# A change to a kernel

A Trainium2 kernel in Tile for eight cores. Each change is traced through the code before it is run; then its result is given, and at the end why.

## The inputs

From the reference program:

~~~python
D_MODEL = 1024
BATCH = 1
SEQ = 1024
DEPTH = 1
M_HEADS = 4
M_QK = 128
M_V = 256
M_CHUNK = 128
A_HEADS = 8
A_DH = 64
A_DV = 2 * A_DH
Q_BLOCK = 128
ROPE_THETA = 10000.0
D_FF = 2816
CONV_W = 3
EPS = 1e-6
M_QK_W = M_HEADS * M_QK
M_V_W = M_HEADS * M_V
N_GATE = 4 * M_HEADS
A_QK_W = A_HEADS * 2 * A_DH
A_V_W = A_HEADS * A_DV
SPLITS = (M_QK_W, M_QK_W, M_V_W, M_V_W, N_GATE, A_QK_W, A_QK_W, A_V_W, D_MODEL, D_MODEL)
D_IN = sum(SPLITS)
kernel_name = "hybrid_mlstm_diffattn_convffn_encoder"
_first_inputs = setup_float32
_narrow_inputs = setup_float32
~~~

The reference program's inputs, by name, type and shape, before any split over the cores:

~~~text
x: bfloat16 [1, 1024, 1024]
norm1: bfloat16 [1, 1024]
w_in: bfloat16 [1, 1024, 8208]
gate_bias: bfloat16 [1, 16]
m_out_norm: bfloat16 [1, 1024]
q_norm: bfloat16 [1, 64]
k_norm: bfloat16 [1, 64]
lam_q1: bfloat16 [1, 64]
lam_k1: bfloat16 [1, 64]
lam_q2: bfloat16 [1, 64]
lam_k2: bfloat16 [1, 64]
a_out_norm: bfloat16 [1, 128]
p_a: bfloat16 [1, 1024, 1024]
p_b: bfloat16 [1, 1024, 1024]
w_o: bfloat16 [1, 1024, 1024]
norm2: bfloat16 [1, 1024]
w_up: bfloat16 [1, 1024, 5632]
conv_w: bfloat16 [1, 3, 1, 5632]
conv_b: bfloat16 [1, 5632]
w_down: bfloat16 [1, 2816, 1024]
~~~

## The kernel

This version passes the check below.

~~~python
import math
import ml_dtypes
import numpy as np
import concourse.bass as bass
from concourse import mybir
from concourse.libnrt import (
    PhysicalAddress,
    get_dma_mask_from_physical,
    logical_to_physical_core_id,
)
from concourse.kernels.custom_comms.mesh import (
    tile_mesh_allgather_device,
    tile_mesh_alltoall_device,
)
BF = mybir.dt.bfloat16
F16 = mybir.dt.float16
F32 = mybir.dt.float32
I32 = mybir.dt.int32
AF = mybir.ActivationFunctionType
ALU = mybir.AluOpType
AX = mybir.AxisListType
G8 = [list(range(8))]
EPS = 1e-6
LAM0 = 0.8 - 0.6 * math.exp(-0.3 * 0)
NODE = 128
def _plan(slot):
    phys = [logical_to_physical_core_id(lg, slot, trn_type="TRN2") for lg in range(NODE)]
    res = {}
    for lg in range(NODE):
        first = lg - lg % 8
        masks = [get_dma_mask_from_physical(phys[first + r], phys[first]) for r in range(8)]
        total = sum(bin(m).count("1") for m in masks)
        res[phys[lg]] = (lg % 8, phys[first], masks[lg % 8], total)
    return [res[p] for p in range(NODE)]
def input_shard_spec():
    return {}
def _consts():
    ident = np.eye(128, dtype=np.float32)
    s = np.arange(128)[:, None]
    l = np.arange(128)[None, :]
    mask = np.concatenate([np.where(s <= l, 0.0, -1e30), np.where(s >= l, 0.0, -1e30)], axis=1)
    sel = np.zeros((128, 8, 128), np.float32)
    for c in range(8):
        for b in (0, 32, 64):
            sel[b + c, c, :] = 1.0
    com = np.concatenate([ident, mask, sel.reshape(128, 1024)], axis=1).astype(ml_dtypes.bfloat16)
    cpc = np.zeros((8, 128, 14), np.float32)
    for p in range(8):
        cpc[p, :, p // 2] = 1.0
        cpc[p, :, 4 + 2 * (p // 2)] = 1.0
        cpc[p, :, 5 + 2 * (p // 2)] = 1.0
        cpc[p, :, 12] = 0.0 if p == 0 else 1.0
        cpc[p, :, 13] = 0.0 if p == 7 else 1.0
    pos = np.arange(1024, dtype=np.float32)
    inv = (np.float32(10000.0) ** (-np.arange(0, 64, 2, dtype=np.float32) / np.float32(64))).astype(np.float32)
    ang = pos[:, None] * inv[None, :]
    cs = np.concatenate([np.cos(ang), np.sin(ang)], axis=1).astype(np.float32)
    return ident, com, cpc, cs
def kernel(tc, ins, outs):
    nc = tc.nc
    V, S, P, T = nc.vector, nc.scalar, nc.gpsimd, nc.tensor
    sy = nc.sync
    id_np, com_np, cpc_np, cs_np = _consts()
    id_d = nc.inline_tensor(id_np, name="k_id")
    com_d = nc.inline_tensor(com_np, name="k_com")
    cpc_d = nc.inline_tensor(cpc_np.reshape(8 * 128, 14), name="k_cpc")
    cs_d = nc.inline_tensor(cs_np, name="k_cs")
    x = ins["x"][0]
    w_in = ins["w_in"][0]
    out = outs[0][0]
    pid = sy.partition_id()
    p128 = pid * 128
    h128 = (pid // 2) * 128
    def rsqrt(pool, xin, n, tag, iters=2):
        p = xin.shape[0]
        ii = pool.tile([p, n], I32, name=tag + "_i")
        y = pool.tile([p, n], F32, name=tag + "_y")
        a = pool.tile([p, n], F32, name=tag + "_a")
        V.tensor_scalar(ii[:], xin.bitcast(I32), 1, None, ALU.logical_shift_right)
        V.tensor_scalar(y[:].bitcast(I32), ii[:], -1.0, 1597463007.0, ALU.mult, ALU.add)
        for _ in range(iters):
            V.tensor_tensor(a[:], y[:], y[:], ALU.mult)
            V.scalar_tensor_tensor(a[:], a[:], -0.5, xin, ALU.mult, ALU.mult)
            V.scalar_tensor_tensor(y[:], a[:], 1.5, y[:], ALU.add, ALU.mult)
        return y
    def kp(ap):
        return ap.rearrange("(k p) c -> p k c", p=128)
    KB = 1024
    nbytes = lambda sh, dt: -(-int(np.prod(sh[1:])) * (2 if dt in (BF, F16) else 4) // 32) * 32
    with tc.sbuf_pool(name="cst", bufs=1) as C, \
         tc.sbuf_pool(name="sml", bufs=1) as A, \
         tc.sbuf_pool(name="rot", bufs=2) as R, \
         tc.sbuf_pool(name="big", bufs=1, reuse_waits="tile") as M, \
         tc.psum_pool(name="psM", bufs=3, reuse_waits="tile") as PM, \
         tc.psum_pool(name="psC", bufs=1, reuse_waits="tile") as PC, \
         tc.psum_pool(name="psT", bufs=2, reuse_waits="tile") as PT, \
         tc.psum_pool(name="ps1", bufs=2, reuse_waits="tile") as P1:
        class Region:
            def __init__(self, lo):
                self.o = lo
            def __call__(self, shape, dt, name):
                t = M.tile(shape, dt, name=name, offset=self.o)
                self.o += nbytes(shape, dt)
                return t
        at = lambda off, shape, dt, name: M.tile(shape, dt, name=name, offset=off)
        O_PA, O_PB, O_WO, O_G0, O_G1 = 0, 16 * KB, 32 * KB, 48 * KB, 66 * KB
        O_G2 = 84 * KB + 512
        O_ML = O_G2 + 18 * KB + 512
        O_AT = O_ML + 38 * KB + 640 + 32
        O_TM = O_AT + 34 * KB + 128
        comb = C.tile([128, 384], BF, name="comb")
        identf_t = C.tile([128, 128], F32, name="identf")
        cpc = C.tile([128, 14], F32, name="cpc")
        identh = C.tile([128, 128], F16, name="identh")
        onesb = C.tile([128, 128], BF, name="onesb")
        n12 = C.tile([128, 17], F32, name="n12")
        vt = C.tile([128, 4, 44], F32, name="vt")
        xTo = C.tile([128, 8, 130], BF, name="xTo")
        hTa = C.tile([128, 8, 130], BF, name="hTa")
        hTb = C.tile([128, 8, 130], BF, name="hTb")
        tg = C.tile([128, 8, 260], BF, name="tg")
        identf = identf_t[:]
        identb = comb[:, 0:128]
        maskn = comb[:, 128:384]
        vb = A.tile([128, 528], BF, name="vb")
        nraw = A.tile([17, 128], BF, name="nraw")
        pm = lambda shape=(128, 512), dt=F32: PM.tile(list(shape), dt, name="pm")
        p1_ = lambda shape=(128, 512), dt=F32: P1.tile(list(shape), dt, name="p1")
        pc_ = lambda shape=(128, 512), dt=F32: PC.tile(list(shape), dt, name="pc")
        pt_ = lambda shape=(128, 512), dt=F32: PT.tile(list(shape), dt, name="pt")
        xr = at(O_PA, [128, 8, 1024], BF, "xr")
        xnT = at(O_G1, [128, 8, 1024], F16, "xnT")
        rw = Region(O_G2)
        Wm = rw([128, 8, 16], BF, "Wm")
        Wa = rw([128, 8, 512], BF, "Wa")
        Wb = rw([128, 8, 384], BF, "Wb")
        Wg = rw([128, 8, 256], BF, "Wg")
        ml = Region(O_ML)
        qkv = ml([128, 8, 385], BF, "qkv")
        o_qT = ml.o
        qT = ml([128, 1024], BF, "qT")
        kT = ml([128, 1024], BF, "kT")
        ml.o += 32
        ha = at(o_qT, [128, 8, 128], BF, "ha")
        sba = at(o_qT + 2 * KB, [128, 8, 130], BF, "sba")
        mog = ml([128, 8, 128], BF, "mog")
        Cb = ml([128, 2, 8, 129], BF, "Cb")
        o_hh = ml.o
        kw = ml([128, 2, 8, 128], BF, "kw")
        hh = at(o_hh, [128, 8, 128], F32, "hh")
        o_gr = ml.o
        gr = ml([8, 4, 128], F32, "gr")
        t1, t2, bb, ee, MM, mu = [ml([8, 2, 128], F32, n) for n in ("t1", "t2", "bb", "ee", "MM", "mu")]
        o_rows = ml.o
        rows = ml([8, 4, 2, 128], F32, "rows")
        spr = [ml([8, 2, 128], F32, f"spr{i}") for i in range(3)]
        NM, ES, IW = [ml([72, 2, 128], BF, n) for n in ("NM", "ES", "IW")]
        selb = ml([72, 8, 128], BF, "selb")
        assert ml.o <= O_AT, ml.o
        ra = Region(O_AT)
        o_pT0 = ra.o
        Ct = ra([128, 8, 2, 64], F16, "Ct")
        St = ra([128, 8, 2, 64], F16, "St")
        qkr = ra([128, 8, 256], F16, "qkr")
        o_cs = ra.o
        cs = ra([128, 8, 64], F32, "cs")
        sbb = ra([128, 8, 130], BF, "sbb")
        o_pT1 = ra.o
        rA = ra([128, 16, 2, 64], F16, "rA")
        rB = ra([128, 16, 2, 64], F16, "rB")
        va = ra([128, 8, 130], F16, "va")
        qTc = [ra([128, 1024], F16, f"qTc{i}") for i in range(2)]
        kTc = [ra([128, 1024], F16, f"kTc{i}") for i in range(2)]
        oo = ra([128, 8, 128], F32, "oo")
        assert ra.o <= O_TM, (ra.o, O_TM)
        tgt = at(O_PB, [128, 8, 256], BF, "tgt")
        sbg = at(O_TM, [128, 8, 260], BF, "sbg")
        def xload(c):
            sy.dma_start(out=xr[:, c, :], in_=x[c * 128:(c + 1) * 128, :])
        def wload(dst, col):
            sy.dma_start(out=dst, in_=kp(w_in[:, bass.ds(col, 128)]))
        def bload(o, n, ap):
            sy.dma_start(out=vb[:, o:o + n], in_=ap.unsqueeze(0).to_broadcast([128, n]))
        sy.dma_start(out=comb[:], in_=com_d[:, 0:384])
        xload(0)
        sy.dma_start(out=nraw[0:8, :], in_=ins["norm1"][0].rearrange("(j p) -> j p", p=128))
        sy.dma_start(out=nraw[8:16, :], in_=ins["norm2"][0].rearrange("(j p) -> j p", p=128))
        sy.dma_start(out=nraw[16:17, :], in_=ins["a_out_norm"][0].unsqueeze(0))
        for c in range(1, 8):
            xload(c)
        sy.dma_start(out=Wm[:], in_=kp(w_in[:, 3072:3088]))
        for i in range(3):
            wload(Wb[:, :, i * 128:(i + 1) * 128], p128 + 3088 + 1024 * i)
        wload(Wa[:, :, 0:128], h128)
        wload(Wa[:, :, 128:256], h128 + 512)
        wload(Wa[:, :, 256:384], p128 + 1024)
        wload(Wa[:, :, 384:512], p128 + 2048)
        bload(0, 16, ins["gate_bias"][0])
        sy.dma_start(out=cpc[:], in_=cpc_d[bass.ds(p128, 128), :])
        sy.dma_start(out=identf_t[:], in_=id_d[:, :])
        sy.dma_start(out=cs[:], in_=cs_d[:, :].rearrange("(c p) f -> p c f", p=128))
        bload(16, 128, ins["m_out_norm"][0, bass.ds(p128, 128)])
        sy.dma_start(out=selb[:], in_=com_d[0:72, 384:1408].rearrange("p (c l) -> p c l", c=8))
        bload(144, 64, ins["q_norm"][0])
        bload(208, 64, ins["k_norm"][0])
        for i, nm in enumerate(("lam_q1", "lam_k1", "lam_q2", "lam_k2")):
            bload(272 + 64 * i, 64, ins[nm][0])
        wload(Wg[:, :, 0:128], p128 + 6160)
        wload(Wg[:, :, 128:256], p128 + 7184)
        wup = ins["w_up"][0]
        wdn = ins["w_down"][0]
        groups = [(g * 3, min(3, 22 - g * 3)) for g in range(8)]
        G = {}
        def gload(g, off):
            b0, n = groups[g]
            wua = at(off, [128, 8, 2, n * 128], BF, f"wua{g}")
            wd = at(off + n * 4 * KB, [128, n, 1024], BF, f"wd{g}")
            ld = sy.dma_start(out=wua[:, :, 1, :], in_=kp(wup[:, 2816 + b0 * 128:2816 + (b0 + n) * 128]))
            sy.dma_start(out=wua[:, :, 0, :], in_=kp(wup[:, b0 * 128:(b0 + n) * 128]))
            sy.dma_start(out=wd[:], in_=wdn[b0 * 128:(b0 + n) * 128, :].rearrange("(k p) c -> p k c", p=128))
            G[g] = (wua, wd)
            return ld
        V.tensor_copy(identh[:], identb)
        V.memset(onesb[:], 1.0)
        pn = pm((128, 1024), BF)
        T.transpose(pn[:, 0:17], nraw[:], identb[0:17, 0:17])
        V.tensor_copy(n12[:], pn[:, 0:17])
        anT = C.tile([128, 1], F32, name="anT")
        V.tensor_scalar(anT[:], n12[:, 16:17], 1.0 - LAM0, None, ALU.mult)
        ss = A.tile([128, 8], F32, name="ss")
        px = [f((128, 1024), BF) for f in (pm, pt_, pm, pt_, pm, p1_, pc_, p1_)]
        for c in range(8):
            jk = at(O_AT + (c % 2) * 2 * KB, [128, 1024], BF, f"jx{c}")
            if c in (1, 3, 5):
                V.tensor_tensor_reduce(out=jk[:], in0=xr[:, c, :], in1=xr[:, c, :], scale=1.0, scalar=0.0,
                                       op0=ALU.mult, op1=ALU.add, accum_out=ss[:, c:c + 1])
            else:
                S.activation(jk[:], xr[:, c, :], AF.Square, accum_out=ss[:, c:c + 1])
            for j in range(8):
                T.transpose(px[j][:, c * 128:(c + 1) * 128], xr[:, c, j * 128:(j + 1) * 128], identb)
        for j in range(8):
            if j in (2, 5, 7):
                S.activation(xnT[:, j, :], px[j][:], AF.Copy, scale=n12[:, j:j + 1])
            else:
                V.tensor_scalar(xnT[:, j, :], px[j][:], n12[:, j:j + 1], None, ALU.mult)
        V.tensor_scalar(ss[:], ss[:], 1.0 / 1024, EPS, ALU.mult, ALU.add)
        rx = rsqrt(A, ss[:], 8, "rx")
        rxh = A.tile([128, 8], F32, name="rxh")
        V.tensor_scalar(rxh[:], rx[:], 0.5, None, ALU.mult)
        wo = at(O_WO, [128, 8, 1024], BF, "wo")
        pa = at(O_PA, [128, 8, 1024], BF, "pa")
        pb = at(O_PB, [128, 8, 1024], BF, "pb")
        gload(0, O_G0)
        sy.dma_start(out=wo[:], in_=kp(ins["w_o"][0]))
        sy.dma_start(out=pa[:], in_=kp(ins["p_a"][0]))
        def xc(k, c):
            return xnT[:, k, c * 128:(c + 1) * 128]
        def attn_tables():
            for qk in range(2):
                g = A.tile([128, 64], F32, name=f"g{qk}")
                P.tensor_scalar(g[:], vb[:, 144 + 64 * qk:208 + 64 * qk], 0.125 if qk == 0 else 1.0, None, ALU.mult)
                ng = A.tile([128, 32], F32, name=f"ng{qk}")
                P.tensor_scalar(ng[:], g[:, 32:64], -1.0, None, ALU.mult)
                b8 = lambda ap: ap.unsqueeze(1).to_broadcast([128, 8, 32])
                P.tensor_tensor(Ct[:, :, qk, 0:32], cs[:, :, 0:32], b8(g[:, 0:32]), ALU.mult)
                P.tensor_tensor(Ct[:, :, qk, 32:64], cs[:, :, 0:32], b8(g[:, 32:64]), ALU.mult)
                P.tensor_tensor(St[:, :, qk, 0:32], cs[:, :, 32:64], b8(ng[:]), ALU.mult)
                P.tensor_tensor(St[:, :, qk, 32:64], cs[:, :, 32:64], b8(g[:, 0:32]), ALU.mult)
        pmg = pc_()
        for c in range(8):
            for k in range(8):
                T.matmul(pmg[:, c * 16:(c + 1) * 16], lhsT=xc(k, c), rhs=Wm[:, k, :], start=(k == 0), stop=(k == 7))
        gt = A.tile([128, 8, 16], F32, name="gt")
        V.tensor_tensor(gt[:], pmg[:, 0:128].rearrange("p (c g) -> p c g", c=8),
                        rx[:].unsqueeze(2).to_broadcast([128, 8, 16]), ALU.mult)
        V.tensor_tensor(gt[:], gt[:], vb[:, 0:16].unsqueeze(1).to_broadcast([128, 8, 16]), ALU.add)
        gt4 = gt[:].rearrange("p c (t h) -> p (c t) h", h=4)
        V.tensor_tensor(gt4, gt4, cpc[:, 0:4].unsqueeze(1).to_broadcast([128, 32, 4]), ALU.mult)
        g4 = A.tile([128, 8, 4], F32, name="g4")
        V.tensor_reduce(g4[:].rearrange("p c t -> p (c t)"), gt4, AX.X, ALU.add)
        P.memset(qkv[:, :, 384:385], 1.0)
        v1 = qkv[:, :, 256:385]
        def proj_m(c):
            ps = pm()
            for k in range(8):
                T.matmul(ps[:], lhsT=xc(k, c), rhs=Wa[:, k, :], start=(k == 0), stop=(k == 7))
            S.activation(qkv[:, c, 0:384], ps[:, 0:384], AF.Copy, scale=rx[:, c:c + 1])
            S.activation(mog[:, c, :], ps[:, 384:512], AF.Tanh, scale=rxh[:, c:c + 1])
        pg = pc_()
        for t in range(4):
            T.matmul(pg[0:8, t * 128:(t + 1) * 128], lhsT=g4[:, :, t], rhs=identf, start=True, stop=True)
        V.tensor_copy(gr[:].rearrange("p a b -> p (a b)"), pg[0:8, :])
        ig = gr[:].rearrange("p (d t) l -> p d t l", t=2)[:, :, 0, :]
        fg = gr[:].rearrange("p (d t) l -> p d t l", t=2)[:, :, 1, :]
        V.tensor_scalar(t1[:], fg, -1.0, None, ALU.mult)
        V.tensor_tensor(t1[:], t1[:], fg, ALU.min)
        S.activation(t1[:], t1[:], AF.Exp)
        S.activation(t1[:], t1[:], AF.Ln, bias=1.0)
        V.tensor_scalar(t2[:], fg, 0.0, None, ALU.min)
        V.tensor_tensor(t2[:], t2[:], t1[:], ALU.subtract)
        for d in range(2):
            o = slice(None) if d == 0 else slice(None, None, -1)
            V.tensor_tensor_scan(bb[:, d, o], t2[:, d, o], t2[:, d, o], 0.0, ALU.add, ALU.bypass)
        V.tensor_tensor(ee[:], ig, bb[:], ALU.subtract)
        for d in range(2):
            o = slice(None) if d == 0 else slice(None, None, -1)
            V.tensor_tensor_scan(MM[:, d, o], ee[:, d, o], ee[:, d, o], -3e38, ALU.max, ALU.bypass)
        lasts = A.tile([8, 4], F32, name="lasts")
        for d, e in ((0, 127), (1, 0)):
            V.tensor_copy(lasts[:, 2 * d:2 * d + 1], bb[:, d, e:e + 1])
            V.tensor_copy(lasts[:, 2 * d + 1:2 * d + 2], MM[:, d, e:e + 1])
        pl = pc_()
        for q in range(4):
            T.matmul(pl[0:1, q * 8:q * 8 + 8], lhsT=lasts[:, q:q + 1], rhs=identf[0:8, 0:8], start=True, stop=True)
        lr = A.tile([1, 4, 8], F32, name="lr")
        V.tensor_copy(lr[:].rearrange("p a b -> p (a b)"), pl[0:1, 0:32])
        mp = A.tile([1, 2, 10], F32, name="mp")
        V.memset(mp[:], 0.0)
        V.tensor_tensor_scan(mp[:, 0, 1:9], lr[:, 1, :], lr[:, 0, :], 0.0, ALU.max, ALU.add)
        V.tensor_tensor_scan(mp[:, 1, 7::-1], lr[:, 3, ::-1], lr[:, 2, ::-1], 0.0, ALU.max, ALU.add)
        pl2 = pc_()
        T.matmul(pl2[0:8, 0:1], lhsT=mp[:, 0, 0:8], rhs=identf[0:1, 0:1], start=True, stop=True)
        T.matmul(pl2[0:8, 1:2], lhsT=mp[:, 1, 1:9], rhs=identf[0:1, 0:1], start=True, stop=True)
        mpc = A.tile([8, 2], F32, name="mpc")
        V.tensor_copy(mpc[:], pl2[0:8, 0:2])
        nkap = A.tile([8, 2], F32, name="nkap")
        for d, e in ((0, 127), (1, 0)):
            V.tensor_scalar(mu[:, d, :], MM[:, d, :], mpc[:, d:d + 1], None, ALU.max)
            V.tensor_scalar(nkap[:, d:d + 1], mu[:, d, e:e + 1], -1.0, None, ALU.mult)
        dec = A.tile([8, 2], F32, name="dec")
        V.tensor_tensor(dec[:], mpc[:], nkap[:], ALU.add)
        S.activation(dec[:], dec[:], AF.Exp)
        for d in range(2):
            S.activation(rows[:, 0, d, :], ee[:, d, :], AF.Exp, bias=nkap[:, d:d + 1])
            S.activation(rows[:, 1, d, :], mu[:, d, :], AF.Exp, bias=mpc[:, d:d + 1], scale=-1.0)
        V.tensor_tensor(t1[:], bb[:], mu[:], ALU.add)
        V.tensor_scalar(t1[:], t1[:], -80.0, None, ALU.max)
        S.activation(rows[:, 2, :, :], t1[:], AF.Exp, scale=-1.0)
        V.tensor_scalar(rows[:, 3, :, :], mu[:], -1.0, None, ALU.mult)
        def split3(src, t, r):
            P.memset(t[:], 0.0)
            V.tensor_copy(t[0:8], src)
            V.tensor_tensor(r[:], src, t[0:8], ALU.subtract)
            V.tensor_copy(t[32:40], r[:])
            V.tensor_tensor(r[:], r[:], t[32:40], ALU.subtract)
            V.tensor_copy(t[64:72], r[:])
        split3(rows[:, 3, :, :], NM, spr[0])
        split3(ee[:], ES, spr[1])
        split3(rows[:, 1, :, :], IW, spr[2])
        pcx = pc_()
        for qi, q in enumerate((0, 2)):
            for d in range(2):
                o = (qi * 2 + d) * 8
                T.matmul(pcx[:, o:o + 8], lhsT=rows[:, q, d, :], rhs=identf[0:8, 0:8], start=True, stop=True)
        ddec = A.tile([8, 2, 8], F32, name="ddec")
        ones8 = at(o_qT, [8, 128], F32, "ones8")
        V.memset(ones8[:], 1.0)
        for d in range(2):
            V.tensor_scalar(ddec[:, d, :], identf[0:8, 0:8], dec[:, d:d + 1], None, ALU.mult)
            T.matmul(pcx[:, 32 + d * 8:40 + d * 8], lhsT=ones8[:], rhs=ddec[:, d, :], start=True, stop=True)
        cols = A.tile([128, 6, 8], F32, name="cols")
        V.tensor_copy(cols[:].rearrange("p a b -> p (a b)"), pcx[:, 0:48])
        wk = lambda d, c: cols[:, d, c:c + 1]
        decc = lambda d, c: cols[:, 4 + d, c:c + 1]
        lm = A.tile([128, 2], F32, name="lm")
        lj = A.tile([128, 64], F32, name="lj")
        for i in range(2):
            V.tensor_tensor(lj[:], vb[:, 272 + 128 * i:336 + 128 * i], vb[:, 336 + 128 * i:400 + 128 * i], ALU.mult)
            V.tensor_reduce(lm[:, i:i + 1], lj[:], AX.X, ALU.add)
        S.activation(lm[:], lm[:], AF.Exp)
        nlam = A.tile([128, 1], F32, name="nlam")
        V.tensor_tensor(nlam[:], lm[:, 1:2], lm[:, 0:1], ALU.subtract)
        V.tensor_scalar(nlam[:], nlam[:], -LAM0, None, ALU.add)
        P.memset(va[:, :, 128:130], 1.0)
        sq = rB[:].rearrange("p a b d -> p (a b d)").bitcast(BF).rearrange("p (c f) -> p c f", c=8)
        for c in range(8):
            ps = (p1_ if c % 2 else pt_)()
            for k in range(8):
                T.matmul(ps[:, 0:384], lhsT=xc(k, c), rhs=Wb[:, k, :], start=(k == 0), stop=(k == 7))
            S.activation(qkr[:, c, :], ps[:, 0:256], AF.Copy, scale=rx[:, c:c + 1])
            S.activation(va[:, c, 0:128], ps[:, 256:384], AF.Copy, scale=rx[:, c:c + 1])
            P.tensor_tensor(sq[:, c, :], qkr[:, c, :], qkr[:, c, :], ALU.mult)
        for c in range(8):
            proj_m(c)
        attn_tables()
        qss = A.tile([128, 32], F32, name="qss")
        V.tensor_reduce(qss[:], sq.rearrange("p c (g d) -> p (c g) d", d=64), AX.X, ALU.add)
        V.tensor_scalar(qss[:], qss[:], 1.0 / 64, EPS, ALU.mult, ALU.add)
        qrr = rsqrt(A, qss[:], 32, "qrr")
        qn = qkr[:].rearrange("p c (g d) -> p (c g) d", d=64)
        for e, lo, hi in ((V, 0, 20), (P, 20, 32)):
            e.tensor_tensor(qn[:, lo:hi, :], qn[:, lo:hi, :], qrr[:, lo:hi].unsqueeze(2).to_broadcast([128, hi - lo, 64]), ALU.mult)
        q4 = qn.rearrange("p (a b) d -> p a b d", b=2)
        Cv = Ct[:].rearrange("p c q d -> p (c q) d").unsqueeze(2).to_broadcast([128, 16, 2, 64])
        Sv = St[:].rearrange("p c q d -> p (c q) d").unsqueeze(2).to_broadcast([128, 16, 2, 64])
        for h in range(2):
            w = slice(h * 8, h * 8 + 8)
            P.tensor_tensor(rB[:, w, :, 0:32], q4[:, w, :, 32:64], Sv[:, w, :, 0:32], ALU.mult)
            V.tensor_tensor(rB[:, w, :, 32:64], q4[:, w, :, 0:32], Sv[:, w, :, 32:64], ALU.mult)
            V.tensor_tensor(rA[:, w], q4[:, w], Cv[:, w], ALU.mult)
        P.memset(qTc[0][64:128, :], 0.0)
        P.memset(qTc[1][0:64, :], 0.0)
        P.memset(kTc[0][64:128, :], 1.0)
        P.memset(kTc[1][0:64, :], 1.0)
        rows_of = (slice(0, 64), slice(64, 128))
        mrow_of = (slice(64, 65), slice(0, 1))
        for hf in range(2):
            for qk, dst in ((1, kTc), (0, qTc)):
                pt = (p1_ if qk else pt_)()
                for i in range(4):
                    c = hf * 4 + i
                    o = pt[:, i * 128:(i + 1) * 128]
                    T.matmul(o, lhsT=rA[:, c * 2 + qk].rearrange("p b d -> p (b d)"), rhs=identh[:], start=True, stop=False)
                    T.matmul(o, lhsT=rB[:, c * 2 + qk].rearrange("p b d -> p (b d)"), rhs=identh[:], start=False, stop=True)
                ts = slice(hf * 512, hf * 512 + 512)
                if qk:
                    S.activation(dst[0][rows_of[0], ts], pt[rows_of[0], :], AF.Copy)
                else:
                    V.tensor_copy(dst[0][rows_of[0], ts], pt[rows_of[0], :])
                S.activation(dst[1][rows_of[1], ts], pt[rows_of[1], :], AF.Copy)
        hb = at(o_cs, [128, 8, 128], BF, "hb")
        pT = [[at((o_pT0, o_pT1)[i], [128, 8, 512], F16, f"pT{i}") for i in range(2)], None]
        oss = A.tile([128, 8], F32, name="oss")
        mx2 = A.tile([128, 2, 2, 8], F32, name="mx2")
        mx = A.tile([128, 2, 8], F16, name="mx")
        def pass1(c):
            for n in range(2):
                ps = [p1_(), p1_()] if n or c >= 4 else [pt_(), pt_()]
                for comp in range(2):
                    T.matmul(ps[comp][:], lhsT=qTc[comp][rows_of[comp], c * 128:(c + 1) * 128],
                             rhs=kTc[comp][rows_of[comp], n * 512:(n + 1) * 512], start=True, stop=True)
                for comp in range(2):
                    V.tensor_reduce(mx2[:, comp, n, c:c + 1], ps[comp][:], AX.X, ALU.max, negate=True)
        def mrow(qh, comp):
            q4_ = slice(qh * 4, qh * 4 + 4)
            V.tensor_tensor(mx[:, comp, q4_], mx2[:, comp, 0, q4_], mx2[:, comp, 1, q4_], ALU.min)
            pmx = (pc_ if qh else pt_)()
            for i in range(4):
                T.matmul(pmx[0:1, i * 128:(i + 1) * 128], lhsT=mx[:, comp, qh * 4 + i:qh * 4 + i + 1], rhs=identh[:], start=True, stop=True)
            S.activation(qTc[comp][mrow_of[comp], qh * 512:(qh + 1) * 512], pmx[0:1, :], AF.Copy)
        def pass2(qh, comp, kt):
            ps = pt_()
            T.matmul(ps[:], lhsT=kTc[comp][:, kt * 128:(kt + 1) * 128],
                     rhs=qTc[comp][:, qh * 512:(qh + 1) * 512], start=True, stop=True)
            S.activation(pT[qh][comp][:, kt, :], ps[:], AF.Exp)
        nh = A.tile([128, 8], F32, name="nh")
        P.memset(nh[:], -0.5)
        ov = A.tile([128, 4, 2, 129], F32, name="ov")
        def pv_early(i):
            po = pc_((128, 2, 129))
            for comp in range(2):
                for kt in range(8):
                    T.matmul(po[:, comp, :], lhsT=pT[0][comp][:, kt, i * 128:(i + 1) * 128], rhs=va[:, kt, 0:129],
                             start=(kt == 0), stop=(kt == 7))
            S.activation(ov[:, i].rearrange("p a b -> p (a b)"), po[:].rearrange("p a b -> p (a b)"), AF.Copy)
        def pv_half(qh, part):
            q4_ = slice(qh * 4, qh * 4 + 4)
            if part:
                for i in range(4):
                    c = qh * 4 + i
                    if qh and i > 1:
                        S.activation(hb[:, c, :], oo[:, c, :], AF.Copy, scale=oss[:, c:c + 1])
                    else:
                        V.tensor_scalar(hb[:, c, :], oo[:, c, :], oss[:, c:c + 1], None, ALU.mult)
                return
            rr = R.tile([128, 4, 2], F32, name="rr")
            ot = ov[:, :, 1, 0:128]
            if qh == 0:
                po = [ov[:, i] for i in range(4)]
                V.reciprocal(rr[:], ov[:, :, :, 128])
            else:
                po = [f((128, 2, 129)) for f in (pm, p1_, pm, p1_)]
                def mm(i, comp, kt):
                    T.matmul(po[i][:, comp, :], lhsT=pT[qh][comp][:, kt, i * 128:(i + 1) * 128], rhs=va[:, kt, 0:129],
                             start=(kt == 0), stop=(kt == 7))
                for i in range(4):
                    for kt in range(8):
                        mm(i, 0, kt)
                for kt in range(8):
                    for i in range(4):
                        mm(i, 1, kt)
                for i in range(4):
                    V.reciprocal(rr[:, i, :], po[i][:, :, 128])
            V.tensor_tensor(rr[:, :, 1], rr[:, :, 1], nlam[:].to_broadcast([128, 4]), ALU.mult)
            for i in range(4):
                if qh and i % 2 == 0:
                    S.activation(ot[:, i, :], po[i][:, 1, 0:128], AF.Copy, scale=rr[:, i, 1:2])
                else:
                    V.tensor_scalar(ot[:, i, :], po[i][:, 1, 0:128], rr[:, i, 1:2], None, ALU.mult)
            for i in range(4):
                c = qh * 4 + i
                V.scalar_tensor_tensor(oo[:, c, :], po[i][:, 0, 0:128], rr[:, i, 0:1], ot[:, i, :], ALU.mult, ALU.add)
                jk = R.tile([128, 128], BF, name="jk4", bufs=1)
                if qh:
                    S.activation(jk[:], oo[:, c, :], AF.Square, accum_out=oss[:, c:c + 1])
                else:
                    V.tensor_tensor_reduce(out=jk[:], in0=oo[:, c, :], in1=oo[:, c, :], scale=1.0, scalar=0.0,
                                           op0=ALU.mult, op1=ALU.add, accum_out=oss[:, c:c + 1])
            V.tensor_scalar(oss[:, q4_], oss[:, q4_], 1.0 / 128, EPS, ALU.mult, ALU.add)
            P.tensor_tensor(oss[:, q4_], oss[:, q4_], nh[:, 0:4], ALU.pow)
        for m, dst in ((1, kT), (0, qT)):
            pt = pm((128, 1024), BF)
            for c in range(8):
                T.transpose(pt[:, c * 128:(c + 1) * 128], qkv[:, c, m * 128:(m + 1) * 128], identb)
            if m:
                S.activation(dst[:], pt[:], AF.Copy, scale=128.0 ** -0.5)
            else:
                V.tensor_copy(dst[:], pt[:])
        for i in range(7):
            V.tensor_scalar(kw[:, 0, i, :], qkv[:, i, 128:256], wk(0, i), 128.0 ** -0.5, ALU.mult, ALU.mult)
            P.tensor_scalar(kw[:, 1, 7 - i, :], qkv[:, 7 - i, 128:256], wk(1, 7 - i), 128.0 ** -0.5, ALU.mult, ALU.mult)
        sc = at(o_gr, [128, 8, 128], F32, "sc")
        for u in range(2):
            pn_ = pm()
            for i in range(4):
                ts = slice((u * 4 + i) * 128, (u * 4 + i + 1) * 128)
                T.matmul(pn_[:, i * 128:(i + 1) * 128], lhsT=kT[:, ts], rhs=qT[:, ts], start=True, stop=True)
            S.activation(sc[:, u * 4:u * 4 + 4, :].rearrange("p a b -> p (a b)"), pn_[:], AF.Copy)
        we = at(O_PB + 4 * KB, [128, 8, 2, 128], BF, "we")
        for c in range(0, 8, 2):
            pw = pm((128, 2, 2, 128))
            for cc in range(2):
                pww = pw[:, cc].rearrange("p d l -> p (d l)")
                T.matmul(pww, lhsT=selb[:, c + cc, :], rhs=NM[:].rearrange("p d l -> p (d l)"), start=True, stop=False)
                T.matmul(pww, lhsT=identb, rhs=maskn, start=False, stop=False)
                for d in range(2):
                    T.matmul(pw[:, cc, d, :], lhsT=ES[:, d, :], rhs=selb[:, c + cc, :], start=False, stop=(d == 1))
            wc = we[:, c:c + 2]
            S.activation(wc.rearrange("p c a b -> p (c a b)"), pw[:].rearrange("p c a b -> p (c a b)"), AF.Exp)
            P.tensor_tensor(wc, wc, sc[:, c:c + 2, :].unsqueeze(2).to_broadcast([128, 2, 2, 128]), ALU.mult)
        qw = at(o_gr + 4 * KB, [128, 4, 2, 256], BF, "qw")
        for u in range(4):
            pn_ = pm((128, 2, 256))
            for i in range(2):
                T.matmul(pn_[:, :, i * 128:(i + 1) * 128], lhsT=selb[:, u * 2 + i, :], rhs=IW[:], start=True, stop=True)
            V.tensor_tensor(qw[:, u], pn_[:], qT[:, u * 256:u * 256 + 256].unsqueeze(1).to_broadcast([128, 2, 256]), ALU.mult)
        cur = [None, None]
        pv = [None, None]
        for i in range(7):
            for d in range(2):
                c = i if d == 0 else 7 - i
                if i % 3 == 0:
                    pv[d] = pm((128, 3, 129))
                    for ii in range(min(3, 7 - i)):
                        c2 = c + ii if d == 0 else c - ii
                        T.matmul(pv[d][:, ii, :], lhsT=kw[:, d, c2, :], rhs=v1[:, c2, :], start=True, stop=True)
                nxt = c + 1 if d == 0 else c - 1
                cn = R.tile([128, 129], F32, name=f"cst{d}")
                if i == 0:
                    V.tensor_copy(cn[:], pv[d][:, 0, :])
                else:
                    V.scalar_tensor_tensor(cn[:], cur[d][:], decc(d, c), pv[d][:, i % 3, :], ALU.mult, ALU.add)
                P.tensor_copy(Cb[:, d, nxt, :], cn[:])
                cur[d] = cn
        gm = A.tile([128, 128], BF, name="gm")
        P.tensor_scalar(gm[:], vb[:, 16:144], 0.5, None, ALU.mult)
        P.tensor_scalar(mog[:], mog[:], 1.0, None, ALU.add)
        P.tensor_tensor(mog[:], mog[:], gm[:].unsqueeze(1).to_broadcast([128, 8, 128]), ALU.mult)
        for c in range(4):
            pass1(c)
        for comp in range(2):
            mrow(0, comp)
        xown = at(o_rows, [128, 1024], BF, "xown")
        vraw = at(o_rows + 4 * KB, [44, 4, 128], BF, "vraw")
        sy.dma_start(out=vraw[:, 0:3, :], in_=ins["conv_w"][0, :, 0, :].rearrange("t (j p) -> j t p", p=128))
        sy.dma_start(out=vraw[:, 3, :], in_=ins["conv_b"][0].rearrange("(j p) -> j p", p=128))
        xhal = at(o_rows + 2 * KB, [2, 1024], BF, "xhal")
        sy.dma_start(out=xown[:], in_=x[bass.ds(p128, 128), :])
        sy.dma_start(out=xhal[0:1, :], in_=x[bass.ds((p128 + 1023) % 1024, 1), :])
        sy.dma_start(out=xhal[1:2, :], in_=x[bass.ds((p128 + 128) % 1024, 1), :])
        P.memset(sbg[:, 0, 0:260:130], 0.0)
        P.memset(sbg[:, 7, 129:260:130], 0.0)
        for c in range(8):
            ps = pc_()
            for k in range(8):
                T.matmul(ps[:, 0:256], lhsT=xc(k, c), rhs=Wg[:, k, :], start=(k == 0), stop=(k == 7))
            S.activation(tgt[:, c, :], ps[:, 0:256], AF.Tanh, scale=rxh[:, c:c + 1])
        for m in range(2):
            pt = pc_((128, 1024), BF)
            for c in range(8):
                T.transpose(pt[:, c * 128:(c + 1) * 128], tgt[:, c, m * 128:(m + 1) * 128], identb)
            S.activation(sbg[:, :, m * 130 + 1:m * 130 + 129], pt[:].rearrange("p (c l) -> p c l", c=8), AF.Copy)
        P.tensor_copy(sbg[:, 1:8, 0:260:130], sbg[:, 0:7, 128:260:130])
        P.tensor_copy(sbg[:, 0:7, 129:260:130], sbg[:, 1:8, 1:260:130])
        gload(2, O_G2)
        pT[1] = [at(O_G1 + i * 8 * KB, [128, 8, 512], F16, f"pT1{i}") for i in range(2)]
        sy.dma_start(out=pb[:], in_=kp(ins["p_b"][0]))
        pt = pc_((128, 1024), BF)
        for j in range(8):
            T.transpose(pt[:, j * 128:(j + 1) * 128], xown[:, j * 128:(j + 1) * 128], identb)
        S.activation(xTo[:, :, 1:129], pt[:].rearrange("p (j l) -> p j l", j=8), AF.Copy)
        pt = pc_((128, 1024), BF)
        for j in range(8):
            T.transpose(pt[:, j * 2:(j + 1) * 2], xhal[:, j * 128:(j + 1) * 128], identb[0:2, 0:2])
        for t in range(4):
            T.transpose(pt[:, 16 + 44 * t:16 + 44 * (t + 1)], vraw[:, t, :], identb[0:44, 0:44])
        p2 = pt[:, 0:16].rearrange("p (j l) -> p j l", j=8)
        V.tensor_scalar(xTo[:, :, 0:1], p2[:, :, 0:1], cpc[:, 12:13], None, ALU.mult)
        V.tensor_scalar(xTo[:, :, 129:130], p2[:, :, 1:2], cpc[:, 13:14], None, ALU.mult)
        V.tensor_copy(vt[:].rearrange("p a b -> p (a b)"), pt[:, 16:16 + 176])
        hss = A.tile([128, 8], F32, name="hss")
        for c in range(8):
            cs_ = slice(c * 128, (c + 1) * 128)
            pn_ = pm()
            pnv = pn_[:, 0:258].rearrange("p (d v) -> p d v", d=2)
            for d in range(2):
                last = (c == 0 and d == 0) or (c == 7 and d == 1)
                T.matmul(pnv[:, d, :], lhsT=we[:, c, d, :], rhs=v1[:, c, :], start=True, stop=last)
                if not last:
                    T.matmul(pnv[:, d, :], lhsT=qw[:, c // 2, d, (c % 2) * 128:(c % 2) * 128 + 128], rhs=Cb[:, d, c, :], start=False, stop=True)
            dn = R.tile([128, 2], F32, name="dn")
            S.activation(dn[:], pnv[:, :, 128], AF.Abs)
            V.tensor_tensor(dn[:], dn[:], cols[:, 2:4, c], ALU.max)
            V.reciprocal(dn[:], dn[:])
            ht = R.tile([128, 128], F32, name="ht")
            S.activation(ht[:], pnv[:, 0, 0:128], AF.Copy, scale=dn[:, 0:1])
            V.scalar_tensor_tensor(hh[:, c, :], pnv[:, 1, 0:128], dn[:, 1:2], ht[:], ALU.mult, ALU.add)
            jk = R.tile([128, 128], BF, name="jk3", bufs=1)
            S.activation(jk[:], hh[:, c, :], AF.Square, accum_out=hss[:, c:c + 1])
        for c in range(4):
            pass1(4 + c)
            for u in range(4):
                pass2(0, c // 2, (c % 2) * 4 + u)
        for comp in range(2):
            mrow(1, comp)
        for i in range(4):
            pv_early(i)
        tile_mesh_alltoall_device(tc, tg[:], sbg[:], replica_groups=G8)
        hssa = A.tile([128, 8, 8], F32, name="hssa")
        tile_mesh_allgather_device(tc, hssa[:], hss[:], "R p f -> S p R f", replica_groups=G8)
        P.tensor_tensor(hh[:], hh[:], mog[:], ALU.mult)
        def send_half(h, src, sb, scale, pool):
            pt = pool((128, 512), BF)
            for c in range(4):
                T.transpose(pt[:, c * 128:(c + 1) * 128], src[:, h * 4 + c, :], identb)
            p3 = pt[:].rearrange("p (c l) -> p c l", c=4)
            S.activation(sb[:, h * 4:h * 4 + 4, 1:129], p3, AF.Copy, scale=scale)
            if h == 0:
                P.memset(sb[:, 0:1, 0:1], 0.0)
                P.memset(sb[:, 7:8, 129:130], 0.0)
                V.tensor_scalar(sb[:, 1:5, 0:1], p3[:, :, 127:128], scale, None, ALU.mult)
                V.tensor_scalar(sb[:, 0:3, 129:130], p3[:, 1:4, 0:1], scale, None, ALU.mult)
            else:
                V.tensor_scalar(sb[:, 5:8, 0:1], p3[:, 0:3, 127:128], scale, None, ALU.mult)
                V.tensor_scalar(sb[:, 3:7, 129:130], p3[:, :, 0:1], scale, None, ALU.mult)
        for comp in range(2):
            for kt in range(8):
                pass2(1, comp, kt)
        with tc.manual_schedule(engines={mybir.EngineType.DVE}):
            hsm = A.tile([128, 8, 8], F32, name="hsm")
            V.tensor_tensor(hsm[:], hssa[:].rearrange("p r c -> p c r"),
                            cpc[:, 4:12].unsqueeze(1).to_broadcast([128, 8, 8]), ALU.mult)
            hs2 = A.tile([128, 8], F32, name="hs2")
            V.tensor_reduce(hs2[:], hsm[:], AX.X, ALU.add)
            V.tensor_scalar(hs2[:], hs2[:], 1.0 / 256, EPS, ALU.mult, ALU.add)
            P.tensor_tensor(hs2[:], hs2[:], nh[:], ALU.pow)
            pv_half(0, 0)
            for c in range(8):
                V.tensor_scalar(ha[:, c, :], hh[:, c, :], hs2[:, c:c + 1], None, ALU.mult)
            for h in range(2):
                send_half(h, ha, sba, 1.0, pm if h else pc_)
            tile_mesh_alltoall_device(tc, hTa[:], sba[:], replica_groups=G8)
            pv_half(0, 1)
            send_half(0, hb, sbb, anT[:, 0:1], pc_)
            pv_half(1, 0)
            pv_half(1, 1)
            send_half(1, hb, sbb, anT[:, 0:1], pt_)
            tile_mesh_alltoall_device(tc, hTb[:], sbb[:], replica_groups=G8)
        first = gload(5, O_AT)
        with tc.issue_after(first.ins):
            gload(1, O_G1)
            gload(3, O_ML)
            gload(4, O_ML + 18 * KB)
        cnt = [0]
        def pnext(shape):
            cnt[0] += 1
            return (pm, p1_, pm, pc_, pm, p1_)[cnt[0] % 6](shape)
        W3 = [(0, 3), (3, 3), (6, 2)]
        def proj(wt, rhs, evac):
            for (b0, n) in W3:
                pg = pnext((128, 3, 130))
                for i in range(n):
                    b = b0 + i
                    for k in range(8):
                        T.matmul(pg[:, i, :], lhsT=wt[:, k, b * 128:(b + 1) * 128], rhs=rhs[:, k, :],
                                 start=(k == 0), stop=(k == 7))
                evac(b0, n, pg)
        z1 = Region(O_TM)
        yT = z1([128, 8, 130], F32, "yT")
        z2 = Region(O_AT + 18 * KB)
        yb = z2([128, 8, 130], BF, "yb")
        x2 = z2([128, 8, 130], F32, "x2")
        x2s = z2([128, 8, 130], BF, "x2s")
        yt_ = [z2([128, 3, 130], F32, f"yt{i}") for i in range(2)]
        xn2 = z2([128, 8, 130], F16, "xn2")
        ms = z2([128, 130], F32, "ms2")
        assert z2.o <= O_TM
        proj(pa, hTa,
             lambda b0, n, pg: V.scalar_tensor_tensor(yT[:, b0:b0 + n, :], tg[:, b0:b0 + n, 0:130], 1.0, pg[:, 0:n, :], ALU.add, ALU.mult))
        def evb(b0, n, pg):
            t = yt_[(b0 // 3) % 2]
            V.scalar_tensor_tensor(t[:, 0:n, :], tg[:, b0:b0 + n, 130:260], 1.0, pg[:, 0:n, :], ALU.add, ALU.mult)
            V.tensor_tensor(yb[:, b0:b0 + n, :], t[:, 0:n, :], yT[:, b0:b0 + n, :], ALU.add)
        proj(pb, hTb, evb)
        gload(6, O_PA + 6 * KB)
        gload(7, O_PA + 24 * KB)
        def evo(b0, n, pg):
            V.scalar_tensor_tensor(x2[:, b0:b0 + n, :], pg[:, 0:n, :], 0.5, xTo[:, b0:b0 + n, :], ALU.mult, ALU.add)
            S.activation(x2s[:, b0:b0 + n, :], x2[:, b0:b0 + n, :], AF.Square)
        proj(wo, yb, evo)
        pss = pnext((128, 130))
        for j in range(8):
            T.matmul(pss[:], lhsT=onesb[:], rhs=x2s[:, j, :], start=(j == 0), stop=(j == 7))
        V.tensor_scalar(ms[:], pss[:], 1.0 / 1024, EPS, ALU.mult, ALU.add)
        z3 = Region(O_WO)
        class Z:
            tile = staticmethod(lambda sh, dt, name: z3(sh, dt, name))
        r2 = rsqrt(Z, ms[:], 130, "r2")
        for j in range(8):
            V.scalar_tensor_tensor(xn2[:, j, :], x2[:, j, :], n12[:, 8 + j:9 + j], r2[:], ALU.mult, ALU.mult)
        xhi = z3([128, 8, 128], BF, "xhi")
        xlo = z3([128, 8, 128], BF, "xlo")
        P.tensor_copy(xhi[:], x2[:, :, 1:129])
        P.tensor_tensor(xlo[:], x2[:, :, 1:129], xhi[:], ALU.subtract)
        pd = [pt_(), pt_()]
        cvs = [[z3([128, 3, 128], F16, f"cv{a}{b}") for a in range(2)] for b in range(2)]
        z5 = Region(O_PA + 2 * KB)
        gls = [z5([128, 3, 128], F16, f"gl{b}") for b in range(2)]
        hfs = [z3([128, 3, 128], BF, f"hf{b}") for b in range(8)]
        z4 = Region(O_PA)
        fin = [z4([128, 512], BF, f"fin{n}") for n in range(2)]
        assert z3.o <= O_G0
        def up(g):
            b0, n = groups[g]
            wua, wd = G[g]
            cv = cvs[g % 2]
            for ag in (1, 0):
                pg = pnext((128, 3, 130))
                for i in range(n):
                    for k in range(8):
                        T.matmul(pg[:, i, :], lhsT=wua[:, k, ag, i * 128:(i + 1) * 128], rhs=xn2[:, k, :],
                                 start=(k == 0), stop=(k == 7))
                for i in range(n):
                    b = ag * 22 + b0 + i
                    S.activation(cv[ag][:, i, :], pg[:, i, 1:129], AF.Identity, scale=vt[:, 1, b:b + 1], bias=vt[:, 3, b:b + 1])
                    V.scalar_tensor_tensor(cv[ag][:, i, :], pg[:, i, 0:128], vt[:, 0, b:b + 1], cv[ag][:, i, :], ALU.mult, ALU.add)
                    V.scalar_tensor_tensor(cv[ag][:, i, :], pg[:, i, 2:130], vt[:, 2, b:b + 1], cv[ag][:, i, :], ALU.mult, ALU.add)
                if ag == 1:
                    S.activation(gls[g % 2][:, 0:n, :], cv[1][:, 0:n, :], AF.Gelu_apprx_tanh)
            V.tensor_tensor(hfs[g][:, 0:n, :], gls[g % 2][:, 0:n, :], cv[0][:, 0:n, :], ALU.mult)
        def down(g, nn):
            b0, n = groups[g]
            wua, wd = G[g]
            for i in range(n):
                T.matmul(pd[nn][:], lhsT=hfs[g][:, i, :], rhs=wd[:, i, nn * 512:(nn + 1) * 512],
                         start=False, stop=(b0 + i == 21), skip_group_check=True)
        allo = []
        for g in range(8):
            up(g)
            if g == 0:
                for n in range(2):
                    for jj in range(4):
                        j = n * 4 + jj
                        T.matmul(pd[n][:, jj * 128:(jj + 1) * 128], lhsT=xhi[:, j, :], rhs=identb, start=(jj == 0), stop=False, skip_group_check=True)
                        T.matmul(pd[n][:, jj * 128:(jj + 1) * 128], lhsT=xlo[:, j, :], rhs=identb, start=False, stop=False, skip_group_check=True)
            if g in (3, 4):
                allo.append(at((O_G0, O_G1)[g - 3], [128, 8, 512], BF, f"allo{g - 3}"))
                P.memset(allo[-1][:], 0.0)
            if g:
                down(g - 1, 0)
        for g in range(4):
            down(g, 1)
        down(7, 0)
        for g in range(4, 8):
            down(g, 1)
        progs = [_plan(0), _plan(1)]
        with tc.collective(replica_groups=G8, shared_outs=[allo[0][:], allo[1][:]], sems=2) as tcc:
            for n in range(2):
                if n:
                    V.tensor_copy(fin[n][:], pd[n][:])
                else:
                    S.activation(fin[n][:], pd[n][:], AF.Copy)
                for arm in tc.SwitchCoreId([mybir.EngineType.Pool], n=NODE if progs[0] == progs[1] else 4 * NODE):
                    rank, dst, mask, total = progs[arm.node_id_4 & 1][arm.pa.phys]
                    to = PhysicalAddress.from_phys(dst, node_id=arm.node_id_4)
                    tcc.remote_dma(allo[n][:, rank, :], fin[n][:], remote_sem=tcc.sems[n], pid=to.pnc, routing_id=to.rid, dma_engine_mask=mask)
                    if rank == 0:
                        tcc.wait_inc(tcc.sems[n], total, acquire=[allo[n][:]])
                sy.dma_start(out=out[:, n * 512:(n + 1) * 512].rearrange("(r p) f -> p r f", p=128), in_=allo[n][:])
~~~

## The check

Each version is built for the chip and then run in the instruction-level simulator with its race detector on. The run must end, and the outputs must be finite and agree with the reference within bounds. A version can fail by a data race, a semaphore race, a deadlock, NaN or inf, wrong values, a read of memory that it has not written, or a refusal by the build. The simulator fills memory that was never written with NaN and refuses most reads of bytes that still belong to an earlier tile. Tile gives a tile its slot at its first write; tiles of one tag take their slots in the order in which the code first writes them, while other ready work may be reordered; a deadlock over slots is found when the kernel is built. The race detector takes semaphore waits and drains, with what follows from them, as order. Queue order serves between TensorE's matmuls and transposes, except in the row-tile case below; on another engine it does not order a compute instruction's write after an earlier compute instruction's read, whatever the distance. It also counts as data races, when nothing orders them, two engines on one PSUM bank and 32-partition quadrant, reads included; two matmuls from different row tiles of one tiling mode into one bank and quadrant; and two Pool instructions in which different Q7 cores both read or both write the same 16 partitions, the cores being counted from each operand's start partition. A wait on an engine's compute instruction covers its earlier compute instructions. Most reads of SBUF or PSUM bytes last written under another tensor's name are refused, padding included.

## Change 1, to the kernel above

~~~diff
--- before.py
+++ after.py
@@ -516,18 +516,6 @@
                 ts = slice((u * 4 + i) * 128, (u * 4 + i + 1) * 128)
                 T.matmul(pn_[:, i * 128:(i + 1) * 128], lhsT=kT[:, ts], rhs=qT[:, ts], start=True, stop=True)
             S.activation(sc[:, u * 4:u * 4 + 4, :].rearrange("p a b -> p (a b)"), pn_[:], AF.Copy)
-        we = at(O_PB + 4 * KB, [128, 8, 2, 128], BF, "we")
-        for c in range(0, 8, 2):
-            pw = pm((128, 2, 2, 128))
-            for cc in range(2):
-                pww = pw[:, cc].rearrange("p d l -> p (d l)")
-                T.matmul(pww, lhsT=selb[:, c + cc, :], rhs=NM[:].rearrange("p d l -> p (d l)"), start=True, stop=False)
-                T.matmul(pww, lhsT=identb, rhs=maskn, start=False, stop=False)
-                for d in range(2):
-                    T.matmul(pw[:, cc, d, :], lhsT=ES[:, d, :], rhs=selb[:, c + cc, :], start=False, stop=(d == 1))
-            wc = we[:, c:c + 2]
-            S.activation(wc.rearrange("p c a b -> p (c a b)"), pw[:].rearrange("p c a b -> p (c a b)"), AF.Exp)
-            P.tensor_tensor(wc, wc, sc[:, c:c + 2, :].unsqueeze(2).to_broadcast([128, 2, 2, 128]), ALU.mult)
         qw = at(o_gr + 4 * KB, [128, 4, 2, 256], BF, "qw")
         for u in range(4):
             pn_ = pm((128, 2, 256))
@@ -552,6 +540,18 @@
                     V.scalar_tensor_tensor(cn[:], cur[d][:], decc(d, c), pv[d][:, i % 3, :], ALU.mult, ALU.add)
                 P.tensor_copy(Cb[:, d, nxt, :], cn[:])
                 cur[d] = cn
+        we = at(O_PB + 4 * KB, [128, 8, 2, 128], BF, "we")
+        for c in range(0, 8, 2):
+            pw = pm((128, 2, 2, 128))
+            for cc in range(2):
+                pww = pw[:, cc].rearrange("p d l -> p (d l)")
+                T.matmul(pww, lhsT=selb[:, c + cc, :], rhs=NM[:].rearrange("p d l -> p (d l)"), start=True, stop=False)
+                T.matmul(pww, lhsT=identb, rhs=maskn, start=False, stop=False)
+                for d in range(2):
+                    T.matmul(pw[:, cc, d, :], lhsT=ES[:, d, :], rhs=selb[:, c + cc, :], start=False, stop=(d == 1))
+            wc = we[:, c:c + 2]
+            S.activation(wc.rearrange("p c a b -> p (c a b)"), pw[:].rearrange("p c a b -> p (c a b)"), AF.Exp)
+            P.tensor_tensor(wc, wc, sc[:, c:c + 2, :].unsqueeze(2).to_broadcast([128, 2, 2, 128]), ALU.mult)
         gm = A.tile([128, 128], BF, name="gm")
         P.tensor_scalar(gm[:], vb[:, 16:144], 0.5, None, ALU.mult)
         P.tensor_scalar(mog[:], mog[:], 1.0, None, ALU.add)
@@ -585,20 +585,8 @@
         gload(2, O_G2)
         pT[1] = [at(O_G1 + i * 8 * KB, [128, 8, 512], F16, f"pT1{i}") for i in range(2)]
         sy.dma_start(out=pb[:], in_=kp(ins["p_b"][0]))
-        pt = pc_((128, 1024), BF)
-        for j in range(8):
-            T.transpose(pt[:, j * 128:(j + 1) * 128], xown[:, j * 128:(j + 1) * 128], identb)
-        S.activation(xTo[:, :, 1:129], pt[:].rearrange("p (j l) -> p j l", j=8), AF.Copy)
-        pt = pc_((128, 1024), BF)
-        for j in range(8):
-            T.transpose(pt[:, j * 2:(j + 1) * 2], xhal[:, j * 128:(j + 1) * 128], identb[0:2, 0:2])
-        for t in range(4):
-            T.transpose(pt[:, 16 + 44 * t:16 + 44 * (t + 1)], vraw[:, t, :], identb[0:44, 0:44])
-        p2 = pt[:, 0:16].rearrange("p (j l) -> p j l", j=8)
-        V.tensor_scalar(xTo[:, :, 0:1], p2[:, :, 0:1], cpc[:, 12:13], None, ALU.mult)
-        V.tensor_scalar(xTo[:, :, 129:130], p2[:, :, 1:2], cpc[:, 13:14], None, ALU.mult)
-        V.tensor_copy(vt[:].rearrange("p a b -> p (a b)"), pt[:, 16:16 + 176])
         hss = A.tile([128, 8], F32, name="hss")
+        hq = at(O_PB + 8 * KB, [128, 8, 128], F32, "hq")
         for c in range(8):
             cs_ = slice(c * 128, (c + 1) * 128)
             pn_ = pm()
@@ -615,8 +603,7 @@
             ht = R.tile([128, 128], F32, name="ht")
             S.activation(ht[:], pnv[:, 0, 0:128], AF.Copy, scale=dn[:, 0:1])
             V.scalar_tensor_tensor(hh[:, c, :], pnv[:, 1, 0:128], dn[:, 1:2], ht[:], ALU.mult, ALU.add)
-            jk = R.tile([128, 128], BF, name="jk3", bufs=1)
-            S.activation(jk[:], hh[:, c, :], AF.Square, accum_out=hss[:, c:c + 1])
+            P.tensor_tensor(hq[:, c, :], hh[:, c, :], hh[:, c, :], ALU.mult)
         for c in range(4):
             pass1(4 + c)
             for u in range(4):
@@ -626,6 +613,7 @@
         for i in range(4):
             pv_early(i)
         tile_mesh_alltoall_device(tc, tg[:], sbg[:], replica_groups=G8)
+        V.tensor_reduce(hss[:], hq[:], AX.X, ALU.add)
         hssa = A.tile([128, 8, 8], F32, name="hssa")
         tile_mesh_allgather_device(tc, hssa[:], hss[:], "R p f -> S p R f", replica_groups=G8)
         P.tensor_tensor(hh[:], hh[:], mog[:], ALU.mult)
@@ -654,12 +642,25 @@
             V.tensor_reduce(hs2[:], hsm[:], AX.X, ALU.add)
             V.tensor_scalar(hs2[:], hs2[:], 1.0 / 256, EPS, ALU.mult, ALU.add)
             P.tensor_tensor(hs2[:], hs2[:], nh[:], ALU.pow)
-            pv_half(0, 0)
+            pt = pm((128, 1024), BF)
+            for j in range(8):
+                T.transpose(pt[:, j * 128:(j + 1) * 128], xown[:, j * 128:(j + 1) * 128], identb)
+            V.tensor_copy(xTo[:, :, 1:129], pt[:].rearrange("p (j l) -> p j l", j=8))
+            pt = pm((128, 1024), BF)
+            for j in range(8):
+                T.transpose(pt[:, j * 2:(j + 1) * 2], xhal[:, j * 128:(j + 1) * 128], identb[0:2, 0:2])
+            for t in range(4):
+                T.transpose(pt[:, 16 + 44 * t:16 + 44 * (t + 1)], vraw[:, t, :], identb[0:44, 0:44])
+            p2 = pt[:, 0:16].rearrange("p (j l) -> p j l", j=8)
+            V.tensor_scalar(xTo[:, :, 0:1], p2[:, :, 0:1], cpc[:, 12:13], None, ALU.mult)
+            V.tensor_scalar(xTo[:, :, 129:130], p2[:, :, 1:2], cpc[:, 13:14], None, ALU.mult)
+            V.tensor_copy(vt[:].rearrange("p a b -> p (a b)"), pt[:, 16:16 + 176])
             for c in range(8):
                 V.tensor_scalar(ha[:, c, :], hh[:, c, :], hs2[:, c:c + 1], None, ALU.mult)
             for h in range(2):
                 send_half(h, ha, sba, 1.0, pm if h else pc_)
             tile_mesh_alltoall_device(tc, hTa[:], sba[:], replica_groups=G8)
+            pv_half(0, 0)
             pv_half(0, 1)
             send_half(0, hb, sbb, anT[:, 0:1], pc_)
             pv_half(1, 0)
~~~

### Trace

**Step 1. Hunks in order.**
- The `we` block (pool tag `pm`, four `pw` tiles; reads `selb`, `NM`, `ES`, `sc`; writes `we`) moves below the `qw` and state loops.
- The `xown`/`xhal`/`vraw` transposes leave tag `pc`; their writes of `xTo` and `vt` leave with them.
- A new tile `hq` at `O_PB + 8 * KB`, `[128, 8, 128]` F32, is added.
- The ScalarE Square with `accum_out=hss` and tile `jk3` go; a Pool square into `hq[:, c, :]` replaces them.
- `V.tensor_reduce(hss[:], hq[:], AX.X, ALU.add)` is added before the allgather.
- Inside `manual_schedule`, `pv_half(0, 0)` moves below the `hTa` exchange, and the transposes come in with tag `pm`, evacuated on VectorE.

**Step 2. The moved `we` block.** Do its inputs still live? `sc` sits at `o_gr`, 4 KiB, and `qw` at `o_gr + 4 * KB`, so the two are disjoint. `NM` and `ES` lie after `rows` (4 KiB) and `spr` (3 KiB). `xown`, `xhal` and `vraw` cover `o_rows` to +5 KiB, so they miss them. `hh` lies on `kw`, not on `sc`. The first reader of `we` outside its block is still the later `lhsT=we[:, c, d, :]`. In `pm` with three slots, `pv[0]` and `pv[1]` take two at i=0, `pv[0]` a third at i=3, and `pv[1]` then needs the first, last read at i=2. At i=6 the same rotation holds, and each pending `pw` waits only for earlier reads. This closes.

**Step 3. The transposes in `pm`.** A `(128, 1024)` BF tile is 2 KiB, one bank. First trip: j=0 fills columns 0:128; the last, j=7, 896:1024. The second tile fills 0:16 and then 16:192, exactly what `p2` and `vt` read. VectorE may read bf16 PSUM at element-aligned addresses, as the Trainium skill's PSUM page states. `xTo` is first read in `evo` and `vt` in `up`, both later. The sources at `o_rows` are now read after the allgather in the code; the next tile there is `wua4`/`wd4`, from `gload(4, ...)`, later in the code. No unwritten byte appears.

**Step 4. DVE order in the manual block.** The order is now `hs2`, the `xTo` and `vt` copies, `ha`, `send_half`, then `pv_half(0, 0)`. Could the two `pt` tiles starve `pm`? They hold two of three slots until `hs2` is done. `hs2` needs `hssa`, then `hss`, and the eight `pn_` tiles come earlier in `pm`. The third slot goes to `send_half(1, ha, ...)`, whose copies follow. `pc` goes from `pv_early(3)` to `send_half(0, ha)` to `send_half(0, hb)`, each freed by an earlier-ranked evacuation. `ov` is written by `pv_early`, turned in place by `pv_half(0, 0)`, and reused by `pv_half(1, 0)` in the same order. No cycle among the PSUM slots.

**Step 5. The square and the reduce.** `P.tensor_tensor(hq[:, c, :], hh..., hh...)` is all SBUF, F32, 128 partitions from partition 0, so each Q7 core stays on its own 16. `hq` to `hss` reduces `[128, 8, 128]` over the last axis to `[128, 8]`: shapes agree and the accumulation is fp32. At c=0, c=4 and c=7 the columns are disjoint, and all eight are written before the reduce. The multiply `P.tensor_tensor(hh[:], hh[:], mog[:], ALU.mult)` now follows a Pool read of `hh`. That is a tracked write-after-read, for which Tile generates the wait. The values match the old sum of squares.

**Step 6. Where `hq` lies.** `O_PB` is 16 KiB. `tgt` takes 16–20 KiB, `we` 20–24 KiB, `hq` 24–28 KiB. `pb = at(O_PB, [128, 8, 1024], BF, "pb")` is 16 KiB wide, 16–32 KiB, so it covers all of `hq`. Who writes first? In the code, `sy.dma_start(out=pb[:], in_=kp(ins["p_b"][0]))` stands before the `hq` loop. `pb` therefore takes its place, by the order of first writes, after `tgt` and `we` but before `hq`.

**Step 7. Does the old overlap of `we` and `pb` show this is harmless?** `we` is read after the `pb` line too, but first written before it. `pb` waits for the release of `we`, and no reader of `we` needs `pb`. For `hq` the direction is reversed: its first write comes after that of `pb`.

**Step 8. Can `hq` take the bytes first?** The `pb` load has no input dependency except its space, and 16–32 KiB is empty at the start. If allocation merely went to whichever DMA was ready, `pb` could have gone in before `tgt` and `we`. Keeping those overlaps in code order places `hq` behind `pb`. If instead the load stays pending on `we` while Pool work is free to claim space, `hq[:, 0, :]` becomes ready after `hh[:, 0, :]`. `we` is released only after the c=7 matmuls, whose `pn_` needs the c=4 slot evacuated. Then `hq` would win, and `pb` would load after the reduce. The printed lines do not show the allocator's rule for tiles placed by offset.

**Step 9. The consequence when `pb` holds the bytes.** `hq` needs `pb` released. Its readers are the matmuls in `proj(pb, hTb, evb)`. Their PSUM tiles rotate through `evb`, which reads `yT`. `yT` comes from `proj(pa, hTa, ...)`, and `hTa` from `sba`, `ha`, `hs2`, `hssa`, `hss`, and finally the reduce of `hq`. The three `pg` tiles of `proj(pb)` also follow those of `proj(pa)` in shared tags. So the release of `pb` depends on `hq`, and `hq` on the release of `pb`: a closed loop over slots, found at build.

**Step 10. Weighing.** Steps 2 to 5 leave values, bounds and PSUM ordering intact. The one serious fault is the `hq`/`pb` overlap with first writes in the wrong order. It would surface before any simulation, as a deadlock. The escape is an allocator that lets `hq` claim its bytes while `pb` is still pending. The forecast is a slot deadlock, with considerable doubt about that rule.

Verdict before the run: it deadlocks (chance of passing: 40 in 100).

### Result

The version deadlocked.

~~~text
concourse.bass_interp.DeadlockException: Deadlock detected!
Tile allo0_2314 (needed by I-2315, InstMemset from kernel.py::769) is waiting for a slot of tag 'offset=49152 bytes=8192 bufs=1 align_bytes=32' of pool 'big' (bufs=1); live tiles on the bytes of that tag's free slots: wua0_333.
Tile hq_1146 (needed by I-1158, InstTensorTensor from kernel.py::606) is waiting for a slot of tag 'offset=24576 bytes=4096 bufs=1 align_bytes=32' of pool 'big' (bufs=1); live tiles on the bytes of that tag's free slots: pb_332.
Tile wua6_1878 (needed by I-1880, InstDMACopy from kernel.py::218) is waiting for a slot of tag 'offset=6144 bytes=12288 bufs=1 align_bytes=32' of pool 'big' (bufs=1); live tiles on the bytes of that tag's free slots: pa_331, pb_332.
Tile wd6_1879 (needed by I-1882, InstDMACopy from kernel.py::220) is waiting for a slot of tag 'offset=18432 bytes=6144 bufs=1 align_bytes=32' of pool 'big' (bufs=1); live tiles on the bytes of that tag's free slots: pb_332.
Tile wd7_1884 (needed by I-1887, InstDMACopy from kernel.py::220) is waiting for a slot of tag 'offset=28672 bytes=2048 bufs=1 align_bytes=32' of pool 'big' (bufs=1); live tiles on the bytes of that tag's free slots: pb_332.
If tiles on the same bytes must be live at the same time, give one of them other bytes, for example with offset= or a larger ring window.
Core 0, ins I-1438, InstTensorReduce from kernel.py::616 deadlocked waiting for instruction I-1210, InstTensorTensor from kernel.py::606 to complete in instruction I-1438
Core 0, ins I-1438, InstTensorReduce from kernel.py::616 deadlocked waiting for instruction I-1236, InstTensorTensor from kernel.py::606 to complete in instruction I-1438
Core 0, ins I-1444, InstRemoteDMABroadcastHostgenTriggerAnt from custom_comms/mesh.py::144 deadlocked waiting for instruction I-1438, InstTensorReduce from kernel.py::616 to complete in instruction I-1444
Core 0, ins I-1445, InstRemoteWaitInc from
~~~

## Trying a fix

Step 9 found this loop: `hq_1146` at offset 24576 waits for `pb_332`, so reduce I-1438 waits for squares I-1210 and I-1236. `hq` needs 4 KiB whose next tile is written after that reduce; the bytes of `sc` at `o_gr` qualify, leaving the `pb` load early.

~~~diff
--- before.py
+++ after.py
@@ -587,5 +587,5 @@
         sy.dma_start(out=pb[:], in_=kp(ins["p_b"][0]))
         hss = A.tile([128, 8], F32, name="hss")
-        hq = at(O_PB + 8 * KB, [128, 8, 128], F32, "hq")
+        hq = at(o_gr, [128, 8, 128], F32, "hq")
         for c in range(8):
             cs_ = slice(c * 128, (c + 1) * 128)
~~~

`sc` is also 4096 bytes and is last read by the products into `we`, which never need `hq`. `qw` starts directly above, and `wua4` is first written after the reduce. The loop is thus gone with no added space. What remains is a fault hidden behind the deadlock, perhaps in the manual VectorE order or the moved transposes; steps 3 and 4 make that unlikely. Chance of passing: 87 in 100.

The patched version passed the check.

The run confirms that `hq` on the bytes of `sc` closes no loop, and no second fault shows; the patched version was not run on a chip. The patch cures the fault for the check. It takes back no part of the change, but the first square now waits for the last product that reads `sc`. `wua4` already waits for `hh`, whose bytes it shares. By the same rule a `pb` load placed after the reduce would remove this loop too, since `hq` would then be written first.

## Why change 1 failed

The rule is that of tiles placed by offset which overlap: Tile keeps their first writes in program order, and each waits for the last use of the tiles written earlier on its bytes. The check's text adds that a tile gets its slot at its first write. Before the change `tgt` and `we` were first written ahead of `pb`, no reader of either needed `pb`, and no `hq` existed.

On a chip. The build stops while the instructions are being ordered, so no program exists and nothing reaches a chip.

The trace in hindsight. Step 6 decided it, placing `hq` inside `pb` and behind it in first writes, and step 9 closed the loop; both hold.

Step 9 argued partly through `evb` and `yT`. That link does not hold `pb` by itself: `pb` is released after the matmuls that read it, and the three `pg` tiles of `proj(pb, hTb, evb)` come from `pm`, `p1` and `pm`, so none of them waits for an `evb` evacuation. A direct link, which step 9 left out, is the operand `hTb`, whose source `hb` is behind `ha` in the DVE manual order.

Step 8 left open that `hq` might claim its bytes while `pb` was pending. The order of first writes rules that out, and the failing run agrees with it. The pass of the patched version supports steps 2 to 5 on the moved `we` block, the `pm` transposes and the Pool square, all of which it keeps.

To carry over. When a change adds or moves a fixed-offset tile over bytes another tile also uses, compare the code order of their first writes, then check whether the release of the earlier tile depends, by any path (here through exchanges and a manual engine order), on data made in the later one.
